# A change to a kernel

A Trainium2 kernel in Tile for eight cores. Each change is traced through the code before it is run; then its result is given, and at the end why.

## The inputs

From the reference program:

~~~python
D_MODEL = 1024
BATCH = 1
SEQ = 512
DEPTH = 2
N_A = DEPTH // 2
N_B = DEPTH - N_A
PLE_DIM = 256
SSM_WIDTH = D_MODEL
SSM_GROUP = 16
SSM_GROUPS = SSM_WIDTH // SSM_GROUP
SSM_STATE = 64
SSM_CHUNK = 128
DT_MIN = 0.001
DT_MAX = 0.1
HEAD_DIM = 64
V_DIM = 2 * HEAD_DIM
N_HEADS = D_MODEL // V_DIM
ATTN_WIDTH = N_HEADS * V_DIM
Q_BLOCK = 128
REL_BUCKETS = 32
REL_MAX_EXACT = REL_BUCKETS // 2
REL_MAX_DIST = 128
EPS = 1e-6
NEG_INF = -1e30
kernel_name = "yoco_s5_diffattn_hybrid"
_drawn_inputs = setup_float32
def setup_float32(seed: int = 0) -> dict:
    key = jax.random.key(0)
    ks = iter(jax.random.split(key, 40))
    def nrm(shape, std):
        return jax.random.normal(next(ks), shape, jnp.float32) * std
    def gain(shape):
        return 1.0 + nrm(shape, 0.02)
    E, G, P, C = SSM_WIDTH, SSM_GROUPS, SSM_STATE, SSM_GROUP
    inp = {}
    inp['x'] = nrm((BATCH, SEQ, D_MODEL), 1.0)
    inp['p'] = nrm((DEPTH, BATCH, SEQ, PLE_DIM), 1.0)
    inp['a_norm_g'] = gain((N_A, D_MODEL))
    inp['a_w_in'] = nrm((N_A, D_MODEL, 2 * E), D_MODEL ** -0.5)
    inp['a_lam_re'] = -0.5 + nrm((N_A, G, P), 0.01)
    inp['a_lam_im'] = jnp.float32(math.pi) * jnp.arange(P, dtype=jnp.float32) + nrm((N_A, G, P), 0.01)
    inp['a_log_dt'] = jax.random.uniform(next(ks), (N_A, G), jnp.float32, math.log(DT_MIN), math.log(DT_MAX))
    inp['a_b_re'] = nrm((N_A, G, P, C), (2 * C) ** -0.5)
    inp['a_b_im'] = nrm((N_A, G, P, C), (2 * C) ** -0.5)
    inp['a_c_re'] = nrm((N_A, G, C, P), 0.5)
    inp['a_c_im'] = nrm((N_A, G, C, P), 0.5)
    inp['a_d'] = nrm((N_A, E), 1.0)
    inp['a_w_glu'] = nrm((N_A, E, 2 * E), E ** -0.5)
    inp['a_w_out'] = nrm((N_A, E, D_MODEL), E ** -0.5)
    inp['kv_norm_g'] = gain((D_MODEL,))
    inp['w_k'] = nrm((D_MODEL, N_HEADS * 2 * HEAD_DIM), D_MODEL ** -0.5)
    inp['w_v'] = nrm((D_MODEL, N_HEADS * V_DIM), D_MODEL ** -0.5)
    inp['k_norm_g'] = gain((HEAD_DIM,))
    inp['b_norm_g'] = gain((N_B, D_MODEL))
    inp['b_w_in'] = nrm((N_B, D_MODEL, N_HEADS * 2 * HEAD_DIM + ATTN_WIDTH), D_MODEL ** -0.5)
    inp['b_q_norm_g'] = gain((N_B, HEAD_DIM))
    inp['b_lam_q1'] = nrm((N_B, HEAD_DIM), 0.1)
    inp['b_lam_k1'] = nrm((N_B, HEAD_DIM), 0.1)
    inp['b_lam_q2'] = nrm((N_B, HEAD_DIM), 0.1)
    inp['b_lam_k2'] = nrm((N_B, HEAD_DIM), 0.1)
    inp['b_subln_g'] = gain((N_B, V_DIM))
    inp['b_w_out'] = nrm((N_B, ATTN_WIDTH, D_MODEL), ATTN_WIDTH ** -0.5)
    inp['rel_bias'] = nrm((REL_BUCKETS, N_HEADS), 0.5)
    inp['ple_w_proj'] = nrm((DEPTH, PLE_DIM, D_MODEL), 0.5 * PLE_DIM ** -0.5)
    inp['ple_w_gate'] = nrm((DEPTH, D_MODEL, D_MODEL), D_MODEL ** -0.5)
    return inp
def setup_float32(seed=0):
    import zlib
    import numpy as np
    out = dict(_drawn_inputs(seed))
    spreads = {}
    factors = {'a_norm_g': 7.872,
     'a_lam_re': 8.0,
     'kv_norm_g': 5.733,
     'k_norm_g': 8.0,
     'b_norm_g': 5.893,
     'b_q_norm_g': 8.0,
     'b_lam_q1': 5.462,
     'b_lam_k1': 8.0,
     'b_subln_g': 8.0}
    for name, (base, spread) in spreads.items():
        noise = np.random.default_rng([zlib.crc32(name.encode()), seed]).standard_normal(out[name].shape)
        drawn = base * np.exp(spread * noise) if base else spread * noise
        out[name] = __import__('jax').numpy.asarray(drawn.astype(out[name].dtype))
    for name, factor in factors.items():
        out[name] = (out[name] * factor).astype(out[name].dtype)
    return out
def setup_inputs():
    return {k: jnp.asarray(v).astype(jnp.bfloat16) for k, v in setup_float32(0).items()}
~~~

## The kernel

This version passes the check below. Parts that the changes do not touch are left out, as marked.

~~~python
import math
import ml_dtypes
import numpy as np
import concourse.bass as bass
import concourse.tile as tile
from concourse import mybir
from concourse.replica_groups import PhysicalAddress, get_dma_mask_from_physical, logical_to_physical_core_id
F32 = mybir.dt.float32
F16 = mybir.dt.float16
BF = mybir.dt.bfloat16
A = mybir.AluOpType
AF = mybir.ActivationFunctionType
AX = mybir.AxisListType
GROUPS = [list(range(8))]
EPS = 1e-6
LAM_INIT = 0.8 - 0.6 * math.exp(-0.3)
TWO_PI = 6.283185
def input_shard_spec():
    s = ("core_a", "core_b", "hbm")
    return {
        "x": (None, s, None),
        "p": (None, None, s, None),
# ... lines 23 to 34 left out
def _bucket(rel):
    n = max(rel, 0)
    if n < 16:
        return n
    nf = np.float32(n)
    v = np.log(nf / np.float32(16)) / np.float32(math.log(128 / 16)) * np.float32(16)
    return min(16 + int(np.float32(v)), 31)
# ... lines 42 to 57 left out
def kernel(tc, ins, outs):
    nc = tc.nc
    out = outs[0]
    V, S, G, PE, SP = nc.vector, nc.scalar, nc.gpsimd, nc.tensor, nc.sync
# ... lines 62 to 67 left out
    with ExitStack() as es:
# ... lines 69 to 72 left out
        dr = es.enter_context(tc.tile_pool(name="dr", bufs=1, space=bass.MemoryType.DRAM))
        es.enter_context(nc.allow_non_contiguous_dma(reason="small parameter layouts"))
        es.enter_context(nc.allow_low_precision(reason="fp16 activations"))
        def bank(name, shape=None, dt=F32):
            return ps.tile(shape or [128, 512], dt, name=name, tag="b")
        ET = mybir.EngineType
# ... lines 79 to 82 left out
        AG = dict(repeat="R p f -> S p R f")
        A2A = dict(rearrange="R p S f -> S p R f")
        def open_(dsts, stream):
            cm = tc.collective(replica_groups=GROUPS, shared_outs=dsts, sems=len(dsts), stream=stream)
            return cm, cm.__enter__(), dsts
        def push(opened, first, srcs, **kw):
            cm, cc, dsts = opened
            these = list(zip(dsts[first:], srcs, cc.sems[first:]))
            incs = [cc.remote_dma_broadcast_einops(d, s_, remote_sem=rs, **kw) for d, s_, rs in these]
            for (d, _, rs), inc in zip(these, incs):
                cc.wait_inc(rs, inc, acquire=[d])
        def send_(opened, srcs, between=None, **kw):
            cm, cc, dsts = opened
            incs = []
            for d, s_, rs in zip(dsts, srcs, cc.sems):
                if len(incs) == 2 and between:
                    between()
                incs.append(cc.remote_dma_broadcast_einops(d, s_, remote_sem=rs, **kw))
            for d, rs, inc in zip(dsts, cc.sems, incs):
                cc.wait_inc(rs, inc, acquire=[d])
            cm.__exit__(None, None, None)
        xt0 = sb.tile([128, 4, 8, 2, 64], F16, name="xt0")
        yallt = sb.tile([128, 4, 8, 128], F16, name="yallt")
        yall = [yallt[:, h] for h in range(4)]
        y2a = sb.tile([128, 8, 64], F16, name="y2a")
        xallt = sb.tile([128, 4, 8, 2, 64], F16, name="xallt")
        xall = [xallt[:, i] for i in range(4)]
        stall = sb.tile([128, 8, 2, 64], F16, name="stall")
        o2a = sb.tile([128, 8, 64], F16, name="o2a")
        V1 = sb.tile([16, 128], BF, name="V1")
        ldt = sb.tile([4, 2], BF, name="ldt")
        cst = sb.tile([128, 73], F32, name="cst")
        bt = sb.tile([128, 2, 4, 16], BF, name="bt")
        ct_n = sb.tile([128, 2, 64], BF, name="ct_n")
        xo = sb.tile([64, 1024], BF, name="xo")
        idb = sb.tile([128, 128], BF, name="idb")
        SP.dma_start(out=xo[:], in_=ins["x"][0])
        S.dma_start(out=idb[:], in_=id_d[:, :])
        SP.dma_start(out=V1[0:4, :], in_=ins["a_lam_re"][0].rearrange("(q g) p -> q (g p)", g=2))
        SP.dma_start(out=V1[4:8, :], in_=ins["a_lam_im"][0].rearrange("(q g) p -> q (g p)", g=2))
        S.dma_start(out=V1[8:16, :], in_=ins["a_norm_g"][0].rearrange("(k p) -> k p", p=128))
        wproj = sb.tile([128, 2, 2, 1024], BF, name="wproj")
        wpr = ins["ple_w_proj"][0].rearrange("(k p) n -> p k n", p=128)
        S.dma_start(out=wproj[:, 0, 0], in_=wpr[:, 0])
        G.dma_start(out=ldt[:], in_=ins["a_log_dt"][0, :].rearrange("(q g) -> q g", g=2))
        G.dma_start(out=cst[:], in_=cst_d[:, :])
        c0 = open_([xt0[:, h].rearrange("p r k t -> p r (k t)") for h in range(4)], "c0")
        pid = SP.partition_id()
        wuz = sb.tile([128, 8, 2, 128], BF, name="wuz", tag="wa")
# ... lines 132 to 138 left out
        V2 = sb.tile([19, 128], BF, name="V2")
        rb = sb.tile([33, 1], BF, name="rb")
        lv = sb.tile([1, 4, 64], BF, name="lv")
        V.memset(rb[:], -1e30)
        two = lambda ap: ap.unsqueeze(1).to_broadcast([1, 2, 64])
        dcol = sb.tile([128, 1], BF, name="dcol")
        dcf = sb.tile([128, 1], F32, name="dcf")
        SP.dma_start(out=dcol[:], in_=ins["a_d"][0, :].rearrange("(p o) -> p o", o=1))
        dum = sb.tile([128, 1], F32, name="dum")
        V.memset(dum[:], 1.0)
        dum2 = sb.tile([128, 1], F32, name="dum2")
        def preload(f):
            S.activation(dum2[:], dum[:], f)
        preload(AF.Exp)
        W = sb.tile([128, 2, 9, 2, 16, 4], F16, name="W")
        KB = sb.tile([128, 8, 128], F16, name="KB")
        XW = sb.tile([128, 2, 8, 4, 2, 16], F16, name="XW")
        id16 = sb.tile([128, 128], F16, name="id16")
        ones = sb.tile([128, 128], BF, name="ones")
        bones = sb.tile([128, 128], BF, name="bones")
        k64 = sb.tile([1, 128], BF, name="k64")
# ... lines 160 to 162 left out
        wm = sb.tile([128, 512], BF, name="wm")
# ... lines 164 to 166 left out
        mgc = sb.tile([128, 2], F32, name="mgc")
# ... lines 168 to 171 left out
        S4 = [psS.tile([128, 512], F32, name=f"S4{i}", tag=f"S4{i}") for i in range(4)]
        def warm(n, b=0):
            for _ in range(n):
                PE.matmul(S4[b][:], lhsT=ones[:], rhs=wm[:], start=True, stop=True)
        ncst = cst[:, 0:9]
        mcst = cst[:, 9:73]
        ssx = sb.tile([64, 1], F32, name="ssx")
        rsx = sb.tile([64, 1], F32, name="rsx")
        junk = rot.tile([128, 1024], BF, name="junk", tag="big")
        xn = sb.tile([64, 1024], F16, name="xn")
        ldw = sb.tile([4, 2, 64], BF, name="ldw")
# ... lines 183 to 189 left out
        pv = sb.tile([128, 20], F32, name="pv")
# ... lines 191 to 193 left out
        dt_ = sb.tile([128, 4], F32, name="dt_")
        S.activation(dt_[:], ld, AF.Exp)
        aa = sb.tile([128, 4], F32, name="aa")
        th = sb.tile([128, 4], F32, name="th")
        na = sb.tile([128, 9, 4], F32, name="na")
        mg = sb.tile([128, 9, 4], F32, name="mg")
        MAGIC = 12582912.0
        angS = sb.tile([128, 2, 36], F32, name="angS")
        rndS = sb.tile([128, 2, 36], F32, name="rndS")
# ... lines 203 to 205 left out
        hvx = sb.tile([64, 1], F32, name="hvx")
        ntx = sb.tile([64, 1], F32, name="ntx")
# ... lines 208 to 222 left out
        scS = sb.tile([128, 2, 36], F32, name="scS")
        S.activation(scS[:], angS[:], AF.Sin, scale=TWO_PI)
        t8 = sb.tile([128, 4], F32, name="t8")
        t8r = sb.tile([128, 4], F32, name="t8r")
# ... lines 227 to 229 left out
        ang = sb.tile([128, 2, 256], F32, name="ang")
        rnd = sb.tile([128, 2, 256], F32, name="rnd")
# ... lines 232 to 238 left out
        fm = sb.tile([128, 8, 4], F32, name="fm")
# ... lines 240 to 246 left out
        pw = sb.tile([128, 2, 36], F32, name="pw")
# ... lines 248 to 252 left out
        pws = sb.tile([128, 3, 9, 4], F16, name="pws")
        xh0 = [sb.tile([128, 4, 64], F16, name=f"xh0{h}") for h in range(2)]
# ... lines 255 to 275 left out
        R = sb.tile([128, 4, 2, 64], F32, name="R")
        def rot_setup():
            G.tensor_copy(
                R[:].rearrange("p q r k -> p q (r k)"),
                mg[:, 8].unsqueeze(2).to_broadcast([128, 4, 128]),
            )
            G.memset(R[:, :, :, 0:1], 0.0)
            G.tensor_tensor(ang[:, 0], ang[:, 0], rnd[:, 0], A.subtract)
# ... lines 284 to 288 left out
        wg = sb.tile([128, 8, 2, 128], BF, name="wg")
        pt = sb.tile([64, 2, 256], BF, name="pt")
        wout = sb.tile([128, 8, 1024], BF, name="wout", tag="wo")
        wgate = sb.tile([128, 8, 1024], BF, name="wgate", tag="wgt")
        wkv = sb.tile([128, 8, 2, 128], BF, name="wkv")
        wqz = sb.tile([128, 8, 2, 128], BF, name="wqz")
        oh = sb.tile([33, 640], BF, name="oh")
        sel = sb.tile([16, 512], BF, name="sel")
# ... lines 297 to 312 left out
        sc = sb.tile([128, 3, 4, 64], F16, name="sc")
# ... lines 314 to 318 left out
        CP = sb.tile([128, 2, 16, 4], BF, name="CP")
# ... lines 320 to 325 left out
        S.activation(ang[:, 1], ang[:, 0], AF.Abs)
        S.activation(scf[:, 0], ang[:, 0], AF.Sin, scale=TWO_PI)
        S.activation(scf[:, 1], ang[:, 1], AF.Sin, scale=-TWO_PI, bias=mgc[:, 0:1])
        S.activation(scf[:, 2], ang[:, 0], AF.Sin, scale=-TWO_PI)
        gg = sb.tile([128, 7, 8, 4], F32, name="gg")
        b8 = lambda ap: ap.unsqueeze(1).to_broadcast([128, 8, 4])
# ... lines 332 to 338 left out
        TX = sb.tile([128, 4, 8, 4, 16], F16, name="TX")
        def cprod(eng, dst, coef, mat, n):
            eng.tensor_tensor(
                dst,
                coef.unsqueeze(3).to_broadcast([128, n, 4, 16]),
                mat.unsqueeze(1).to_broadcast([128, n, 4, 16]),
                A.mult,
            )
        def cadd(eng, dst, T, r):
            for g2 in range(2):
                pr = slice(64 * g2, 64 * g2 + 64)
                eng.tensor_tensor(
                    dst[pr, r, :, :, g2].rearrange("p n q c -> p (n q) c"),
                    T[pr, 2 * r].rearrange("p n q c -> p (n q) c"),
                    T[pr, 2 * r + 1].rearrange("p n q c -> p (n q) c"),
                    A.add,
                )
        XS = sb.tile([128, 2, 8, 128], F16, name="XS")
        def xs_transpose(xp, r, n0, n1):
            for n in range(n0, n1):
                PE.transpose(xp[:, n - n0], XW[:, r, n].rearrange("p q g c -> p (q g c)"), id16[:])
        def wprod(eng, dst, coef, mat):
            eng.tensor_tensor(
                dst,
                coef.unsqueeze(2).to_broadcast([128, 9, 16, 4]),
                mat.unsqueeze(1).to_broadcast([128, 9, 16, 4]),
                A.mult,
            )
        def wadd(eng, r):
            for g2 in range(2):
                pr = slice(64 * g2, 64 * g2 + 64)
                eng.tensor_tensor(
                    W[pr, r, :, g2].rearrange("p n c q -> p n (c q)"),
                    TW[pr, 2 * r].rearrange("p n c q -> p n (c q)"),
                    TW[pr, 2 * r + 1].rearrange("p n c q -> p n (c q)"),
                    A.add,
                )
        TW = sb.tile([128, 4, 9, 16, 4], F16, name="TW", tag="wb")
# ... lines 377 to 387 left out
        def pu_part(k0, k1):
            for k in range(k0, k1):
                PE.matmul(pu[:], lhsT=wuz[:, k, 0], rhs=xt0[:, k // 2, :, k % 2], start=k == 0, stop=k == 7)
        u = sb.tile([128, 8, 64], F16, name="u")
# ... lines 392 to 405 left out
        did = sb.tile([128, 128], F16, name="did")
# ... lines 407 to 419 left out
        Sv = sb.tile([128, 4, 2, 64], F16, name="Sv")
        for q in range(4):
            S.copy(Sv[:, q].rearrange("p r k -> p (r k)"), S4[q][:, 0:128])
        P1 = sb.tile([128, 4, 2, 64], F16, name="P1")
        P2 = sb.tile([128, 4, 2, 64], F16, name="P2")
        gt = sb.tile([128, 4, 2, 64], F16, name="gt")
        H = sb.tile([128, 4, 2, 64], F16, name="H")
        Q1 = sb.tile([128, 4, 2, 64], F16, name="Q1")
        Q2 = sb.tile([128, 4, 2, 64], F16, name="Q2")
        def hv(t_, h):
            return t_[:, 2 * h : 2 * h + 2]
        def fl(t_, h):
            return hv(t_, h).rearrange("p q r k -> p (q r k)")
        def rotate(d1, d2, src, h, e2, e1):
            sch = sc[:, :, 2 * h : 2 * h + 2]
            ea, eb = e2 if isinstance(e2, tuple) else (e2, e2)
            ea.tensor_tensor(hv(d2, h)[:, :, 0], hv(src, h)[:, :, 1], sch[:, 0], A.mult)
            eb.tensor_tensor(hv(d2, h)[:, :, 1], hv(src, h)[:, :, 0], sch[:, 2], A.mult)
            e1.tensor_tensor(
                hv(d1, h), hv(src, h), sch[:, 1].unsqueeze(2).to_broadcast([128, 2, 2, 64]), A.mult
            )
# ... lines 441 to 446 left out
        G.dma_start(out=oh[:], in_=oh_d[:, :])
        G.dma_start(out=rb[0:32, :], in_=ins["rel_bias"][:, :])
# ... lines 449 to 455 left out
        def pz_part(k0, k1):
            for k in range(k0, k1):
                PE.matmul(pz[:], lhsT=wuz[:, k, 1], rhs=xt0[:, k // 2, :, k % 2], start=k == 0, stop=k == 7)
# ... lines 459 to 479 left out
        tz = sb.tile([128, 512], F32, name="tz", tag="f2a")
        S.activation(tz[:], pz[:], AF.Tanh, scale=0.5)
        yp = bank("yp", [128, 8, 64])
        for tau in range(8):
# ... lines 484 to 499 left out
        y = [sb.tile([128, 128], F16, name=f"y{h}") for h in range(4)]
# ... lines 501 to 509 left out
        def gate_part(k0, k1, i):
            for k in range(k0, k1):
                SP.dma_start(out=half(wgate, k, k + 1, i)[:, 0], in_=half(wgt_r, k, k + 1, i)[:, 0])
        gate_part(3, 4, 0)
        zz = sb.tile([128, 512], F32, name="zz", tag="f2b")
        V.scalar_tensor_tensor(zz[:], tz[:], 1.0, pz[:], A.add, A.mult)
        def transpose_own(dst, src, n, ident, dt, scale=1.0):
            tp = bank("tpo", [128, n, 64], dt)
            for k in range(n):
                PE.transpose(tp[:, k], src[:, k * 128 : (k + 1) * 128], ident[0:64, 0:64])
            S.mul(dst, tp[:], scale)
        xoT = sb.tile([128, 8, 64], BF, name="xoT")
        transpose_own(xoT[:], xo[:], 8, idb, BF)
        pTt = []
        for l in range(2):
            pT = sb.tile([128, 2, 64], BF, name=f"pT{l}")
            transpose_own(pT[:], pt[:, l], 2, idb, BF, scale=1.0 - 0.5 * l)
            pTt.append(pT)
        pp = sb.tile([128, 8, 64], F16, name="pp")
        ppt = [sb.tile([128, 512], F16, name=f"ppt{l}") for l in range(2)]
        def ple_proj(l):
            pps = bank("pps", [128, 8, 64])
            for c in range(8):
                for k in range(2):
                    PE.matmul(
                        pps[:, c],
                        lhsT=wproj[:, l, k, c * 128 : (c + 1) * 128],
                        rhs=pTt[l][:, k],
                        start=k == 0,
                        stop=k == 1,
                    )
            S.mul(pp[:], pps[:], 0.5)
        def ple_tok(l, o_):
            for k in range(2):
                for a in range(2):
                    PE.matmul(
                        o_[64 * a : 64 * a + 64, :], lhsT=pTt[l][:, k],
                        rhs=wproj[:, l, k, 512 * a : 512 * a + 512], start=k == 0, stop=k == 1,
                    )
            S.mul(ppt[l][:], o_, 0.5 + 0.5 * l)
        warm(3)
        scr = dr.tile([128 * 640], BF, name="scr")
        TB = sb.tile([128, 512], BF, name="TB")
        skew = scr[127 : 127 + 128 * 639].rearrange("(p f) -> p f", f=639)[:, 0:512]
        y2 = sb.tile([128, 8, 64], F16, name="y2")
        y2f = y2[:].rearrange("p s f -> p (s f)")
        for h in range(4):
# ... lines 557 to 562 left out
            tb = rot.tile([128, 128], F32, name="tb")
            S.activation(tb[:], pgb[:], AF.Tanh, scale=0.5)
            ts_ = slice(128 * h, 128 * h + 128)
            V.scalar_tensor_tensor(tb[:], tb[:], 1.0, zz[:, ts_], A.add, A.mult)
# ... lines 567 to 573 left out
        pv2 = sb.tile([128, 19], F32, name="pv2")
# ... lines 575 to 577 left out
        line = sb.tile([128, 640], BF, name="line")
# ... lines 579 to 590 left out
        lp2 = sb.tile([1, 2, 64], F32, name="lp2")
        V.tensor_tensor(lp2[:], lv[:, 0::2], lv[:, 1::2], A.mult)
        lse = sb.tile([1, 2], F32, name="lse")
        onef = sb.tile([1, 128], F32, name="onef")
        V.memset(onef[:], 1.0)
        epsf = sb.tile([1, 1], F32, name="epsf")
        V.memset(epsf[:], 1024.0 * EPS)
        V.reduce_sum(lse[:], lp2[:], axis=AX.X)
        gsub = sb.tile([128, 1], F32, name="gsub")
        V.tensor_scalar(gsub[:], g_sub, 0.5 * (1.0 - LAM_INIT), None, A.mult)
        gq8 = sb.tile([128, 1], F32, name="gq8")
# ... lines 602 to 610 left out
        wkvf = sb.tile([128, 8, 2, 128], F16, name="wkvf")
        wqzf = sb.tile([128, 8, 2, 128], F16, name="wqzf", tag="wb")
        def square64(sq, xs, h):
            S.activation(sq[:, 4 * h : 4 * h + 4], xs, AF.Square)
        def sumsq64(sp_, sq, h):
            for c in range(4 * h, 4 * h + 4):
                PE.matmul(sp_[:], lhsT=ones[:], rhs=sq[:, c], start=c == 0, stop=c == 7)
        def meansq64(sp_, name):
            ms = sb.tile([128, 64], F32, name=name + "ms")
            V.tensor_scalar(ms[:], sp_[:], 1.0 / 1024, EPS, A.mult, A.add)
            return ms
        def mm64(o_, w, act, c0, c1):
            for c in range(c0, c1):
                for k in range(8):
                    PE.matmul(
                        o_[:, c - c0],
                        lhsT=w[:, k, c * 128 : (c + 1) * 128],
                        rhs=act[:, k],
                        start=False,
                        stop=k == 7,
                        skip_group_check=True,
                    )
        def layer_tail(res, wo, act, wgt, name, middle):
            x1 = sb.tile([128, 8, 64], F16, name=name + "x1", tag="tx1")
            sq = sb.tile([128, 8, 64], BF, name=name + "sq1", tag="tsq")
# ... lines 636 to 645 left out
            def sums(h):
                for c in range(4 * h, 4 * h + 4):
                    for a in range(2):
                        PE.matmul(
                            nss[64 * a : 64 * a + 64], lhsT=sq[:, c], rhs=ones[:, 0:1], start=name == "A" and c == 0, stop=c == 7,
                            skip_group_check=True,
                        )
            sums(0)
            pg = [bank(name + f"pg{i}", [128, 256]) for i in range(2)]
            def gate(k0, k1, i):
                for k in range(k0, k1):
                    for a in range(2):
                        PE.matmul(
                            pg[i][64 * a : 64 * a + 64], lhsT=x1[:, k],
                            rhs=wgt[:, k, 512 * a + 256 * i : 512 * a + 256 * i + 256],
                            start=k == 0, stop=k == 7,
                        )
# ... lines 663 to 674 left out
            hv_, rs, nt_ = (sb.tile([128, 1], F32, name=name + nm) for nm in ("hv", "rs", "nt"))
            ms, mul, magic = nss, 4.0 / 1024, 1597463007.0 + 4 * 2**23
            if name == "A":
                ms, mul, magic = sb.tile([128, 1], F32, name=name + "ms"), 1.0, 1597463007.0
# ... lines 679 to 684 left out
            ths = [rot.tile([128, 256], F16, name=name + "th", tag="tth") for _ in range(2)]
            for i in range(2):
                S.activation(ths[i][:], pg[i][:], AF.Tanh, scale=rs[:])
            return ths
        def gated(l, th, i):
            V.tensor_tensor(th[:], th[:], ppt[l][:, 256 * i : 256 * i + 256], A.mult)
        x2a = sb.tile([128, 2, 2, 2, 64], F16, name="x2a")
        x2t = [x2a[:, i].rearrange("p c a t -> p (c a) t") for i in range(2)]
        kt = lambda k: 4 * (k % 2) + k // 2
        xp = sb.tile([128, 8, 64], F16, name="xp", tag="txp")
        def res_a(po, h):
            PE.matmul(
                po[:].rearrange("p c t -> p (c t)"), lhsT=idb[:],
                rhs=xoT[:, 4 * h : 4 * h + 4].rearrange("p c t -> p (c t)"), start=True, stop=False, skip_group_check=True,
            )
        def res_b(po, h):
            for i in range(2):
                PE.matmul(
                    po[:, 2 * i : 2 * i + 2], lhsT=id16[:], rhs=x2a[:, i, :, h], start=i == 0, stop=False,
                    skip_group_check=True,
                )
# ... lines 706 to 722 left out
        def fold(eng, dst, src, g, i, h):
            kv = lambda t: t.rearrange("p (a h c) i n -> p h a c i n", a=2, h=2)[:, h, :, :, i]
            eng.tensor_tensor(
                kv(dst[:]), kv(src[:]),
                g.rearrange("p (a h c) -> p h a c", a=2, h=2)[:, h].unsqueeze(3).to_broadcast([128, 2, 2, 128]),
                A.mult,
            )
        warm(2)
        sq2 = sb.tile([128, 8, 64], BF, name="sq2", tag="tsq")
# ... lines 732 to 740 left out
        iv2 = sb.tile([128, 64], F32, name="iv2")
        st = sb.tile([128, 2, 64], F16, name="st")
# ... lines 743 to 756 left out
        nl1 = sb.tile([1, 1], F32, name="nl1")
        onesf = sb.tile([1, 128], F32, name="onesf")
        V.memset(onesf[:], 1.0)
        nlam = sb.tile([128, 1], F32, name="nlam")
        e2c = sb.tile([1, 512], BF, name="e2c")
        V.tensor_copy(e2c[:].rearrange("o (r t) -> o r t", r=8), e2row)
        order = [kt(k) for k in range(8)]
        def fold_k(dst, src, g, ks):
            for k in ks:
                G.tensor_scalar(dst[:, k, 1], src[:, k, 1], g[:, k : k + 1], None, A.mult)
        fold_k(wkvf, wkv, g_kv, order[0:5])
        wout2 = sb.tile([128, 8, 1024], BF, name="wout2", tag="wo")
        wgate2 = sb.tile([128, 8, 1024], BF, name="wgate2", tag="wgt")
        SP.dma_start(out=wout2[:], in_=ins["b_w_out"][0].rearrange("(k p) n -> p k n", p=128))
        SP.dma_start(out=wproj[:, 1], in_=ins["ple_w_proj"][1].rearrange("(k p) n -> p k n", p=128))
        SP.dma_start(out=wgate2[:], in_=ins["ple_w_gate"][1].rearrange("(k p) n -> p k n", p=128))
        o2 = sb.tile([128, 8, 64], F16, name="o2")
        o2f = o2[:].rearrange("p s f -> p (s f)")
        stt, scr_ps = {}, {}
        lo, hi, al = slice(0, 256), slice(256, 512), slice(0, 512)
        pk, pq = bank("pk"), bank("pq")
        sqs = [sb.tile([128, 512], BF, name=nm + "sq") for nm in "kq"]
        raw = [sb.tile([128, 512], F32, name=nm + "raw", tag=t) for nm, t in (("k", "f2a"), ("q", "f2b"))]
        for h in range(4):
            for i, (o_, w) in enumerate(((pk, wkvf), (pq, wqzf))):
                for k in range(2):
                    PE.matmul(
                        o_[:], lhsT=w[:, kt(2 * h + k), 0], rhs=xall[h][:, :, k],
                        start=h + k == 0, stop=h == 3 and k == 1,
                    )
                if h == 3:
                    S.activation(sqs[i][:], o_[:], AF.Square)
        def proj(o_, w, k0, k1):
            for k in range(k0, k1):
                PE.matmul(o_[:], lhsT=w[:, kt(k), 1], rhs=xall[k // 2][:, :, k % 2], start=k == 0, stop=k == 7)
        kqss = bank("kqss", [128, 20])
        for t in range(4):
            PE.matmul(
                kqss[:, 4 * t : 4 * t + 4], lhsT=e2c[:, 128 * t : 128 * t + 128], rhs=k64[:, 0:4], start=t == 0,
                stop=False, skip_group_check=True,
            )
        def kq_sums(i):
            for t in range(4):
                PE.matmul(
                    kqss[:, 4 * t + 2 * i : 4 * t + 2 * i + 2], lhsT=sqs[i][:, 128 * t : 128 * t + 128],
                    rhs=bones[:, 0:128:64], start=False, stop=True, skip_group_check=True,
                )
        ivn = [sb.tile([128, 8], F32, name=f"ivn{i}") for i in range(2)]
        rn = [sb.tile([128, 8], F32, name=f"rn{i}") for i in range(2)]
        rhl = [sb.tile([128, 2, 8], BF, name=f"rhl{i}") for i in range(2)]
        rTs = [sb.tile([16, 128], BF, name=f"rTs{i}") for i in range(2)]
        kT = sb.tile([128, 512], F16, name="kT")
        qT = sb.tile([128, 512], F16, name="qT")
        rT = bank("rT", [16, 2, 128], BF)
        pvt = bank("pvt")
        vT = sb.tile([128, 8, 64], F16, name="vT")
        def rnorm_inv(i):
            V.reciprocal(
                ivn[i][:].rearrange("p (t c) -> p t c", t=4),
                kqss[:, 0:16].rearrange("p (t i c) -> p t i c", t=4, i=2)[:, :, i],
            )
            S.activation(rhl[i][:, 0], ivn[i][:], AF.Sqrt, scale=64.0)
            S.activation(rn[i][:], ivn[i][:], AF.Sqrt, scale=64.0)
        def rnorm_low(i):
            V.tensor_tensor(rhl[i][:, 1], rn[i][:], rhl[i][:, 0], A.subtract)
        def rspread(i):
            PE.transpose(rT[:, i], rhl[i][:].rearrange("p h n -> p (h n)"), idb[:])
            V.tensor_copy(rTs[i][:], rT[:, i])
        def rrows(i):
            for t in range(4):
                PE.matmul(
                    S4[2 + i][:, 128 * t : 128 * t + 128],
                    lhsT=sel[:, 128 * t : 128 * t + 128], rhs=rTs[i][:], start=True, stop=True,
                )
        def score_bias(St, b):
            for c in range(2):
                PE.matmul(
                    St[c], lhsT=idb[:], rhs=TB[:, 384 - 128 * b : 512], start=b > 0, stop=False,
                    skip_group_check=True,
                )
        St3 = [S4[c][:] for c in range(2)]
        St2 = [S4[2 + c][:, 0:384] for c in range(2)]
        kq_sums(0)
        rnorm_inv(0)
        V.tensor_scalar(raw[0][:, lo], pk[:, lo], g_k, None, A.mult)
        warm(1)
        S.mul(raw[0][:, hi], pk[:, hi], g_k)
        kq_sums(1)
        rnorm_inv(1)
        S.mul(raw[1][:], pq[:], gq8[:])
        S.activation(lse[:], lse[:], AF.Exp)
        warm(1, 3)
        score_bias(St3, 3)
        rnorm_low(0)
        rspread(0)
        rnorm_low(1)
        proj(pvt, wkvf, 0, 1)
        rspread(1)
        rrows(0)
        rrows(1)
        proj(pvt, wkvf, 1, 4)
        V.tensor_tensor(kT[:], raw[0][:], S4[2][:], A.mult)
        for hs in (hi, lo):
            V.tensor_tensor(qT[:, hs], raw[1][:, hs], S4[3][:, hs], A.mult)
        V.scalar_tensor_tensor(nl1[:], lse[:, 1:2], -LAM_INIT, lse[:, 0:1], A.add, A.subtract)
        fold_k(wkvf, wkv, g_kv, order[5:8])
        for k in order[0:4]:
            S.mul(wqzf[:, k, 1], wqz[:, k, 1], g_b[:, k : k + 1])
        fold_k(wqzf, wqz, g_b, order[4:8])
        def scores(St, b):
            n = 128 * (b + 1)
            qs = slice(128 * b, 128 * b + 128)
            for c in range(2):
                d_ = slice(64 * c, 64 * c + 64)
                PE.matmul(St[c], lhsT=qT[d_, qs], rhs=kT[d_, 0:n], start=False, stop=True, skip_group_check=True)
            scr_ps[b] = St
        scores(St3, 3)
        nlp = kqss[:, 16:17]
        PE.matmul(nlp, lhsT=onesf[:], rhs=nl1[:], start=True, stop=True)
        score_bias(St2, 2)
        scores(St2, 2)
        pvb = bank("pvb")
        pv_ = pvb[:].bitcast(F16)[:, 0:512].rearrange("p (t d) -> p t d", t=4)
        vv = sb.tile([128, 4, 128], F16, name="vv")
        z_ = sb.tile([128, 8, 64], F32, name="z_")
        zf = z_[:].rearrange("p r t -> p (r t)")
        e_ = sb.tile([128, 512], F32, name="e_", tag="f2c")
        zz2 = sb.tile([128, 512], F32, name="zz2")
        SM = sb.tile([128, 4, 2], F32, name="SM")
        RR = sb.tile([128, 4, 2], F32, name="RR")
        rat = sb.tile([128, 4], F32, name="rat")
        SSO = sb.tile([128, 6, 4], F32, name="SSO")
        def exps(b):
            n = 128 * (b + 1)
            nm, St = stt[b], scr_ps[b]
            E = sb.tile([128, 2, n], F16, name=f"E{b}")
            for c in range(2):
                S.activation(
                    E[:, c], St[c], AF.Exp, bias=nm[:, c : c + 1], accum_out=SM[:, b, c : c + 1]
                )
            stt[b] = E
        dg = [sb.tile([128, 128], BF, name=f"dg{b}") for b in range(4)]
        tps = {}
        def first_term(b):
            E = stt[b]
            tps[b] = S4[0 if b % 2 else 1][:].rearrange("p (k q) -> p k q", k=4)
            for kb in range(b + 1):
                PE.matmul(
                    tps[b][:, kb], lhsT=E[:, 0, 128 * kb : 128 * kb + 128], rhs=id16[:], start=kb == 0, stop=False,
                    skip_group_check=True,
                )
        def second_term(b):
            E = stt[b]
            V.tensor_tensor(rat[:, b : b + 1], SM[:, b, 0:1], nlam[:], A.mult)
            V.reciprocal(RR[:, b, 1:2], SM[:, b, 1:2])
            V.tensor_scalar(dg[b][:], idb[:], RR[:, b, 1:2], rat[:, b : b + 1], A.mult, A.mult)
            for kb in range(b + 1):
                PE.matmul(
                    tps[b][:, kb], lhsT=E[:, 1, 128 * kb : 128 * kb + 128], rhs=dg[b][:], start=False, stop=True,
                    skip_group_check=True,
                )
        def pt_copy(b, copy):
            stt[b] = rot.tile([128, 4, 128], BF, name="PT")
            copy(stt[b][:, 0 : b + 1], tps[b][:, 0 : b + 1])
        def pv_mm(b):
            for kb in range(b + 1):
                PE.matmul(op[b], lhsT=stt[b][:, kb], rhs=vv[:, kb], start=kb == 0, stop=kb == b)
        def squares(b):
            sq = rot.tile([128, 128], BF, name="osq")
            S.activation(sq[:], op[b], AF.Square, accum_out=SSO[:, 0, b : b + 1])
        s1 = bank("s1")
        pz2 = bank("pz2")
        St1 = [s1[:, 0:256], pvb[:, 256:512]]
        St0 = [S4[2 + c][:, 384:512] for c in range(2)]
        op = {3: S4[3][:, 0:128], 2: pvb[:, 256:384], 1: S4[2][:, 0:128], 0: s1[:, 0:128]}
        score_bias(St1, 1)
        scores(St1, 1)
        proj(pvt, wkvf, 4, 8)
        def max_part(b, c):
            if c == 0:
                stt[b] = sb.tile([128, 2], F32, name=f"nm{b}")
            V.tensor_reduce(stt[b][:, c : c + 1], scr_ps[b][c], axis=AX.X, op=A.max, negate=True)
        max_part(3, 0)
        V.tensor_copy(nlam[:], nlp[:])
        max_part(3, 1)
        exps(3)
        max_part(2, 0)
        max_part(2, 1)
        exps(2)
        max_part(1, 0)
        max_part(1, 1)
        exps(1)
        first_term(3)
        score_bias(St0, 0)
        scores(St0, 0)
        second_term(3)
        proj(pz2, wqzf, 0, 4)
        max_part(0, 0)
        max_part(0, 1)
        exps(0)
        first_term(2)
        second_term(2)
        V.tensor_tensor(vT[:], pvt[:].rearrange("p (r t) -> p r t", r=8), r2all, A.mult)
        for t in range(4):
            PE.transpose(pv_[:, t], vT[:, 2 * t : 2 * t + 2].rearrange("p r t -> p (r t)"), id16[:])
        proj(pz2, wqzf, 4, 8)
        pt_copy(3, V.tensor_copy)
        S.copy(vv[:], pv_)
        first_term(1)
        second_term(1)
        pt_copy(2, S.copy)
        first_term(0)
        second_term(0)
        V.tensor_tensor(z_[:], pz2[:].rearrange("p (r t) -> p r t", r=8), r2all, A.mult)
        S.activation(e_[:], zf, AF.Tanh, scale=0.5)
        pv_mm(3)
        pv_mm(2)
        squares(3)
        squares(2)
        pt_copy(1, V.tensor_copy)
        pt_copy(0, V.tensor_copy)
        V.scalar_tensor_tensor(zz2[:], e_[:], 1.0, zf, A.add, A.mult)
        pv_mm(1)
        pv_mm(0)
        squares(1)
        squares(0)
        ss_, el, l0, r_, hs_, ns_ = (SSO[:, i] for i in range(6))
        V.tensor_copy(l0, SM[:, :, 0])
        V.scalar_tensor_tensor(el, l0, EPS, l0, A.mult, A.mult)
        tpf = S4[1][:]
        ple_tok(1, tpf)
        warm(5)
        V.scalar_tensor_tensor(l0, ss_, 1.0 / 128, el, A.mult, A.add)
        V.tensor_scalar(r_.bitcast(I32), l0.bitcast(I32), -0.5, 1597463007.0, A.mult, A.add)
        V.tensor_scalar(hs_, l0, -0.5, None, A.mult)
        for _ in range(2):
            V.tensor_tensor(ns_, r_, r_, A.mult)
            V.tensor_tensor(ns_, ns_, hs_, A.mult)
            V.scalar_tensor_tensor(r_, ns_, 1.5, r_, A.add, A.mult)
        on = sb.tile([128, 4, 128], F16, name="on")
        for b in (0, 1, 2, 3):
            if b % 2:
                S.mul(on[:, b], op[b], r_[:, b : b + 1])
            else:
                V.tensor_scalar(on[:, b], op[b], r_[:, b : b + 1], None, A.mult)
        oT = [bank(f"oT{h}", [128, 2, 128], F16) for h in range(2)]
        for b in range(4):
            PE.transpose(oT[b // 2][:, b % 2], on[:, b], id16[:])
        for h in range(2):
            qs = slice(256 * h, 256 * h + 256)
            V.scalar_tensor_tensor(
                o2f[:, qs], oT[h][:].rearrange("p b q -> p (b q)"), gsub[:], zz2[:, qs], A.mult, A.mult
            )
        send_(c4, [o2[:]], **A2A)
        warm(5)
        fallt = sb.tile([128, 2, 8, 256], BF, name="fallt", tag="wa2")
        fall = [fallt[:, i] for i in range(2)]
        parts = [fall[i][64 * a : 64 * a + 64] for i in range(2) for a in range(2)]
        gather = [tc.collective(replica_groups=GROUPS, shared_outs=parts, sems=4, stream="c5")]
        gather.append(gather[0].__enter__())
        xpt = sb.tile([128, 512], F16, name="xpt")
        def flip(x1):
            for c in range(4):
                for a in range(2):
                    PE.matmul(
                        tpf[64 * a : 64 * a + 64, 128 * c : 128 * c + 128], lhsT=x1[:, 4 * a + c], rhs=id16[:],
                        start=False, stop=True, skip_group_check=True,
                    )
        ths = layer_tail(res_b, wout2, o2a, wgate2, "B", flip)
        V.tensor_copy(xpt[:], tpf)
        for i in range(2):
            gated(1, ths[i], i)
            V.tensor_tensor(fall[i][:, 0], ths[i][:], xpt[:, 256 * i : 256 * i + 256], A.add)
        c5 = gather[1]
        for arm in tc.SwitchCoreId([ET.Pool], n=128):
            rank = arm.logical % 8
            first = arm.logical - rank
            chip = [logical_to_physical_core_id(first + r) for r in range(8)]
            to = PhysicalAddress.from_phys(chip[0])
            masks = [get_dma_mask_from_physical(c, chip[0]) for c in chip]
            if rank == 0:
                c5.wait_entry_barrier(synchronizes=parts)
                for f, sem in zip(parts, c5.sems):
                    c5.wait_inc(sem, sum(m.bit_count() for m in masks[1:]), acquire=[f])
            else:
                for f, sem in zip(parts, c5.sems):
                    c5.remote_dma(
                        f[:, rank], f[:, 0], remote_sem=sem,
                        pid=to.pnc, routing_id=to.rid, dma_engine_mask=masks[rank],
                    )
        gather[0].__exit__(None, None, None)
        outr = out[0].rearrange("(r p) d -> p r d", p=64)
        with tc.If(pid == 0):
            for i in range(2):
                for a in range(2):
                    SP.dma_start(
                        out=outr[:, :, 512 * a + 256 * i : 512 * a + 256 * i + 256], in_=fall[i][64 * a : 64 * a + 64]
                    )
~~~

## The check

Each version is built for the chip and then run in the instruction-level simulator with its race detector on. The run must end, and the outputs must be finite and agree with the reference within bounds. A version can fail by a data race, a semaphore race, a deadlock, NaN or inf, wrong values, a read of memory that it has not written, or a refusal by the build. The simulator fills memory that was never written with NaN and refuses most reads of bytes that still belong to an earlier tile. Tile gives a tile its slot at its first write; tiles of one tag take their slots in the order in which the code first writes them, while other ready work may be reordered; a deadlock over slots is found when the kernel is built.

## Change 1, to the kernel above

~~~diff
--- before.py
+++ after.py
@@ -968,18 +968,18 @@
         first_term(0)
         second_term(0)
         V.tensor_tensor(z_[:], pz2[:].rearrange("p (r t) -> p r t", r=8), r2all, A.mult)
-        S.activation(e_[:], zf, AF.Tanh, scale=0.5)
         pv_mm(3)
         pv_mm(2)
         squares(3)
         squares(2)
         pt_copy(1, V.tensor_copy)
         pt_copy(0, V.tensor_copy)
-        V.scalar_tensor_tensor(zz2[:], e_[:], 1.0, zf, A.add, A.mult)
         pv_mm(1)
         pv_mm(0)
         squares(1)
         squares(0)
+        S.activation(e_[:], zf, AF.Tanh, scale=0.5)
+        G.scalar_tensor_tensor(zz2[:], e_[:], 1.0, zf, A.add, A.mult)
         ss_, el, l0, r_, hs_, ns_ = (SSO[:, i] for i in range(6))
         V.tensor_copy(l0, SM[:, :, 0])
         V.scalar_tensor_tensor(el, l0, EPS, l0, A.mult, A.mult)
~~~

### Trace

1. The diff has two hunks' worth of moves.
 - Removed: `S.activation(e_[:], zf, AF.Tanh, scale=0.5)` before `pv_mm(3)`. It touches `e_` (SBUF, F32, tag `f2c`) and `z_` (SBUF, F32).
 - Removed: `V.scalar_tensor_tensor(zz2[:], e_[:], 1.0, zf, A.add, A.mult)` before `pv_mm(1)`. It touches `zz2`, `e_` and `z_`.
 - Added after `squares(0)`: the same Tanh on S, then the same arithmetic on `G`. No shape, tag, semaphore or PSUM bank is edited.

2. Producer of the moved reads. `z_` is written by `V.tensor_tensor(z_[:], pz2[:]..., r2all, A.mult)`, still before both moved lines. `zf` is `z_[:].rearrange("p r t -> p (r t)")`, 8 x 64 = 512 F32 columns, and all of them are written. Does anything between the old and new places overwrite `z_` or `e_`? The lines between are `pv_mm`, `squares` and `pt_copy`. They write `op[b]` in PSUM, `osq`, `SSO[:, 0, b]` and the `PT` tiles. None names `z_` or `e_`, so both inputs keep the values they had.

3. Consumer. `zz2` is first read in `o2f[:, qs], oT[h][:]..., gsub[:], zz2[:, qs], A.mult, A.mult`, with `qs` 0:256 and then 256:512. The G write covers 0:512 and stands before it in program order. The pair is now Pool to Vector instead of Vector to Vector. Could the Vector read run early? Tile records the write of `zz2` and emits the semaphore wait across engines, so the read waits. S to G on `e_` and V to G on `z_` get waits in the same way.

4. Q7 cores. The Trainium skill's GPSIMD page warns that consecutive Pool instructions do not hold the cores back from each other when one reads partitions that a different core wrote. Here all three operands are 128-partition tiles starting at partition 0, and the operation is elementwise, so core k reads and writes partitions 16k to 16k+15. The inputs come from S and V, and neither comes from a preceding Pool instruction. The hazard has no pair to act on.

5. Operand memory on GpSimd. The engine has no PSUM access. `zz2`, `e_` and `z_` are all `sb.tile` with F32. The Vector read of `pz2` in PSUM stays on V, as do `oT` and `gsub`. The immediate 1.0 needs no pointer operand. The memory rule holds.

6. Instruction on GpSimd. Is the two-operator form legal there? Printed Pool arithmetic includes `G.tensor_tensor(ang[:, 0], ..., A.subtract)` and, in `fold_k`, `G.tensor_scalar(..., g[:, k : k + 1], None, A.mult)`. No printed line uses `G.scalar_tensor_tensor`. The Trainium skill does not say whether this opcode is accepted on Pool; it describes Pool elementwise work as legal but slower. Add and mult are ordinary fp32 operators there. No printed line supports a refusal, but this point stays open as the main risk.

7. Slot of `e_`. Its first write moves later. Between the old and new places the new first writes are `PT` and `osq` in `rot` and none with tag `f2c`, so the printed `f2c` order does not change. A later release of `z_` and `e_` matters only if a later tile takes their slot, and no later printed tile has tag `f2c` or `z_`.

8. Queue cycles. S now runs `squares(1)` and `squares(0)` before Tanh in text order. Those need `pv_mm(1)` and `pv_mm(0)`, which need `stt[1]` and `stt[0]` from `pt_copy` on V and `vv` from S. None needs `e_` or `zz2`. G waits only for Tanh and `z_`. The send of `o2` comes after `zz2` is consumed, and no earlier Pool line depends on it. No cycle closes.

9. PSUM neighbours. `squares(1)` reads `S4[2]`, and `squares(0)` reads `s1`. Tanh reads SBUF only, so moving it adds no bank access. The later `ple_tok(1, tpf)` writes `S4[1]`, untouched by the moved lines.

10. Values. `(e_ + 1.0) * zf` keeps its operator order and its F32 tiles. Pool's ordinary elementwise path computes in fp32, so the result agrees with the Vector form well within the bounds. V sharing a port with G costs time only.

11. Weighing. Data flow, slots, queues and values all close. The riskiest new access is the Pool write of `zz2`, closed by Tile's dependency into the `o2f` line. The one open matter is the build's acceptance of the opcode on Pool. The forecast is a pass with that reservation, a refusal by the build being the likeliest failure.

Verdict before the run: it passes the check (chance of passing: 56 in 100).

### Result

The version was refused by the build.

~~~text
ValueError: I-1247: Engine Pool is invalid for TensorScalarPtr instruction. Must be DVE. A scalar_tensor_tensor runs only on the Vector engine (DVE), and the compiler refuses the program. Use nc.vector.scalar_tensor_tensor
~~~

## Trying a fix

Step 6 left this open: the message refuses `G.scalar_tensor_tensor(zz2[:], e_[:], 1.0, zf, A.add, A.mult)` because Pool cannot run its TensorScalarPtr instruction, which must be on DVE. The product can stay on Pool as a `tensor_scalar` add and a `tensor_tensor` multiply.

~~~diff
--- before.py
+++ after.py
@@ -980,5 +980,6 @@
         squares(0)
         S.activation(e_[:], zf, AF.Tanh, scale=0.5)
-        G.scalar_tensor_tensor(zz2[:], e_[:], 1.0, zf, A.add, A.mult)
+        G.tensor_scalar(e_[:], e_[:], 1.0, None, A.add)
+        G.tensor_tensor(zz2[:], e_[:], zf, A.mult)
         ss_, el, l0, r_, hs_, ns_ = (SSO[:, i] for i in range(6))
         V.tensor_copy(l0, SM[:, :, 0])
~~~

Both forms have printed uses on `G`, in `fold_k` and `rot_setup`, and the add and multiply keep their F32 order. The new risk is the second Pool instruction reading `e_` just written by the first; Tile records this dependency and adds the wait, and both start at partition 0 and cover 128 partitions, so each core reads only its own share. No tile or slot is added. An immediate add on Pool has no printed twin, a small doubt, so a pass is likely. Chance of passing: 91 in 100.

The patched version passed the check.

The pass confirms that Pool accepts both calls here, the immediate add included, and that the values stay within bounds; the version was not run on a chip. The patch cures the fault for the check, with no order beyond the data dependencies. The late Tanh and the gate arithmetic on Pool are kept; only the fused single instruction is given up. The other printed `scalar_tensor_tensor` calls are already on `V` and need no mending.

## Why change 1 failed

The rule comes from the build's message: a `scalar_tensor_tensor` runs only on the Vector engine, whatever its operands are. Shapes, dtypes, slots and order play no part, and no schedule could avoid the refusal. Before the change the same arithmetic was issued on `V`, the engine that the build demands, and that protected it.

On a chip. The build refuses this version, so no program exists and nothing reaches a chip.

The trace in hindsight. Step 6 reached the deciding line and asked the right question, "Is the two-operator form legal there?", then left it open, and step 11 still forecast a pass. From a Pool that accepts `G.tensor_tensor` and `G.tensor_scalar` with `None` as second scalar, it does not follow that Pool accepts the fused form. The patched version shows the difference: the same arithmetic passes there as two simpler calls.

The printed code hints at the rule without proving it: every `scalar_tensor_tensor` in it before the change, such as those that write `zz`, `tb`, `nl1`, `el` and `o2f`, is on `V`, while the printed Pool arithmetic uses simpler calls. An engine rule known to the builder would have settled it before a run.

Step 7 lists only `PT` and `osq` as first writes between the two places and misses `SSO`, which `squares(3)` writes first; `SSO` does not carry the tag `f2c`, so the conclusion there is unchanged. The checks on data flow, `f2c` and queue order could not decide the case.

To carry over. When a change moves an instruction from the Vector engine to another engine, check that the exact instruction is legal there, not only that the engine can reach its operands: `scalar_tensor_tensor` runs only on the Vector engine, while the patched version's `tensor_scalar` add and `tensor_tensor` multiply passed on Pool.
